# A change to a kernel

A Trainium2 kernel in raw Bass. Each change is traced through the code before it is run; then its result is given, and at the end why.

## The inputs

From the reference program:

~~~python
D_MODEL = 1024
BATCH = 1
SEQ = 256
DEPTH = 2
GRID_W = 64
CTX_LEN = 256
N_MIXERS = 3
N_MOD = 9
FFN_HIDDEN = 256 * ((8 * D_MODEL + 767) // 768)
FFN_RESIDUAL = 0.5
DN_HEAD_DIM = 128
DN_HEADS = D_MODEL // DN_HEAD_DIM
DN_CONV = 5
DN_CHUNK = 64
SWA_HEAD_DIM = 64
SWA_HEADS = D_MODEL // SWA_HEAD_DIM
SWA_KV_HEADS = SWA_HEADS // 4
WINDOW = 128
ATTN_BLOCK = 128
RET_HEADS = 4
RET_QK_DIM = D_MODEL // RET_HEADS
RET_V_DIM = 2 * RET_QK_DIM
RET_CHUNK = 128
ROPE_BASE = 10000.0
EPS = 1e-6
DEPTH_2 = 1
MEM_LEN = 256
NEG_INF = -1e30
CONV_DIM = D_MODEL
CONV_KERNEL = 31
SSD_INNER = 2 * D_MODEL
SSD_HEAD_DIM = 64
SSD_HEADS = SSD_INNER // SSD_HEAD_DIM
SSD_GROUPS = 4
SSD_STATE = 128
SSD_CONV = 4
SSD_CHUNK = 128
SSD_XBC = SSD_INNER + 2 * SSD_GROUPS * SSD_STATE
ATTN_HEADS = 16
ATTN_KV_HEADS = 4
ATTN_HEAD_DIM = 64
ATTN_DIM = ATTN_HEADS * ATTN_HEAD_DIM
ATTN_KV_DIM = ATTN_KV_HEADS * ATTN_HEAD_DIM
ATTN_WINDOW = 128
REL_BUCKETS = 32
REL_MAX_DIST = 128
XATTN_HEADS = 4
def setup_inputs(seed=0):
    out = dict(first_inputs(seed))
    for name, value in second_inputs(seed + 1).items():
        if name != "x":
            out[name + "_2"] = value
    return out
def setup_inputs(seed=0):
    import zlib
    import numpy as np
    out = dict(_drawn_inputs(seed))
    spreads = {}
    factors = {'norm_g': 5.744,
     'dn_o_gain': 8.0,
     'swa_q_gain': 8.0,
     'swa_k_gain': 8.0,
     'swa_sink': 8.0,
     'rel_table_2': 28.777,
     'norm_mix_2': 4.604,
     'gate_bias_2': 31.88,
     'conv_dw_b_2': 31.827,
     'conv_ln_g_2': 39.525,
     'conv_ln_b_2': 184.73,
     'ssd_conv_b_2': 32.759,
     'ssd_D_2': 200.0,
     'ssd_norm_g_2': 30.564,
     'attn_q_norm_2': 8.0,
     'attn_k_norm_2': 8.0,
     'attn_sinks_2': 200.0,
     'norm_xattn_2': 8.0,
     'norm_mem_2': 8.0,
     'xattn_q_norm_2': 8.0,
     'xattn_k_norm_2': 8.0,
     'norm_mlp_2': 14.176}
    for name, (base, spread) in spreads.items():
        noise = np.random.default_rng([zlib.crc32(name.encode()), seed]).standard_normal(out[name].shape)
        drawn = base * np.exp(spread * noise) if base else spread * noise
        out[name] = __import__('jax').numpy.asarray(drawn.astype(out[name].dtype))
    for name, factor in factors.items():
        out[name] = (out[name] * factor).astype(out[name].dtype)
    return out
~~~

## The kernel

This version passes the check below. Parts that the changes do not touch are left out, as marked.

~~~python
from contextlib import ExitStack
import concourse.bass as bass
from concourse import mybir
F32 = mybir.dt.float32
F32R = mybir.dt.float32r
ACT = mybir.ActivationFunctionType
ALU = mybir.AluOpType
AX_X = mybir.AxisListType.X
P = 128
D = 1024
KT = D // P
CTX, LAT = 256, 256
TOK = CTX + LAT
FFN = 2816
FT = FFN // P
EPS = 1e-6
BANK = 512
UNIT = 8
# ... lines 19 to 21 left out
CHUNKS = TOK // P
BLK, SMALL = 32, 5
# ... lines 24 to 30 left out
    def mark(self, *names):
        self.count += 1
        for name in names:
            assert self.steps.setdefault(name, self.count) == self.count, f"two steps are called {name}"
        return self.sem, 1
    def after(self, *name):
        if name not in self.steps:
            assert not self.counted, f"nothing makes {name}"
            return self.sem, 1
        return self.sem, self.steps[name]
class Feed:
    def __init__(self, plan):
        self.base, self.source = {}, []
# ... lines 44 to 47 left out
    def unit(self, stream, tile):
        return self.base[stream] + tile // UNIT
# ... lines 50 to 75 left out
        self.PE, self.AC, self.DV, self.PO = (
            Progress(sem(name), steps.setdefault(name, {}), counted)
            for name in ("pe_done", "act_done", "dve_done", "pool_done"))
# ... lines 79 to 85 left out
        self.X = f("residual", KT, TOK)
        self.W = f("weights_landing", LANDS, 1024)
        self.WH, self.WL = (f(n, SLOTS, 1024, dtype=F32R) for n in ("weights_hi", "weights_lo"))
        self.B = [ctx.enter_context(nc.psum_tensor(f"bank{b}", [P, BANK], F32)) for b in range(4)]
        self.upper = ctx.enter_context(nc.psum_tensor("upper_banks", [P, 4 * BANK], F32))
        self.B += [self.upper[:, b * BANK:(b + 1) * BANK] for b in range(4)]
        self.C = {}
# ... lines 93 to 101 left out
        self.mod, self.scale, self.gate = f("mod", 288), f("scale", 2, 3, 16), f("gate", 2, 3, 16)
        self.rms, self.rr = f("rms", 96), f("rr", 96)
        self.region = -(-nc.sbuf_base // 32) * 32
        self.region_end = nc.sbuf_top
        self.F = Feed([(n, dram[n]) for n in STREAMS])
# ... lines 107 to 112 left out
        at = self.at
        r = lambda name, kb, *shape: at(name, int(kb * KB), *shape, dtype=F32R)
        f = lambda name, kb, *shape: at(name, int(kb * KB), *shape)
        self.n_hi, self.n_lo = r("normed_hi", 0, KT, TOK), r("normed_lo", 16, KT, TOK)
        self.work = f("norm_work", 32, KT, TOK)
        self.hid_hi, self.hid_lo = r("hidden_hi", 32, FT, TOK), r("hidden_lo", 76, FT, TOK)
        self.sqs = f("square_sums", 133, TOK)
        self.sil, self.sq = f("silus", 120, 2, TOK), f("squares", 120, 2, TOK)
# ... lines 121 to 128 left out
        self.o_hi, self.o_lo = r("dn_o_hi", 32, KT, TOK), r("dn_o_lo", 48, KT, TOK)
# ... lines 130 to 140 left out
        self.vnew, self.vnd, self.S = ([f(f"dn_{n}{d}", 120 + m + .5 * d, P) for d in range(2)] for m, n in enumerate(("vnew", "vnd", "state")))
        self.osq, self.ostat = f("dn_osq", 124, TOK), f("dn_ostat", 123, 32)
        self.rope, self.window = f("rope", 124, 2, LAT), f("window", 126, 2, TOK)
# ... lines 144 to 162 left out
        self.cme, self.st = f("ssd_cme", 10, 3, 2, P), f("ssd_st", 15, 2, P)
# ... lines 164 to 173 left out
        self.relu, self.square = f("relus", 88, 4, LAT), f("relu_squares", 92, 4, LAT)
def feed_act(k, act, limit):
    F = k.F
    while F.hi_made < limit:
        u = F.hi_made
        act.wait_ge(k.landed[u % LANDS], 16 * (u // LANDS + 1))
        if u >= SLOTS:
            act.wait_ge(*k.PE.after("unit used", u - SLOTS))
        k.nc.scalar.activation(k.WH[:, u % SLOTS, :], k.W[:, u % LANDS, :], ACT.Copy).then_inc(*k.AC.mark(("unit hi", u)))
        F.hi_made += 1
def feed_pool(k, pool, limit):
    F = k.F
# ... lines 186 to 191 left out
def three(nc, out, lhs, rhs, start, stop):
    (lh, ll), (rh, rl) = lhs, rhs
    nc.tensor.matmul(out, ll, rh, start=start, stop=False, skip_group_check=True)
    nc.tensor.matmul(out, lh, rl, start=False, stop=False, skip_group_check=True)
    return nc.tensor.matmul(out, lh, rh, start=False, stop=stop, skip_group_check=True)
def tile_parts(k, pe, stream, tile, width=P):
    per = 1024 // width
    u, at = k.F.base[stream] + tile // per, tile % per * width
    if at == 0:
        pe.wait_ge(*k.PO.after("unit lo", u))
    return k.WH[:, u % SLOTS, at:at + width], k.WL[:, u % SLOTS, at:at + width]
def linear(k, pe, st, stream, n_tiles, depth, x, tokens, freed, ready=None, first=1, beside=None, banks=4):
# ... lines 204 to 207 left out
        mm = three(nc, k.B[n % banks][:, 0:tokens], w, x(d), d == 0, d == depth - 1)
# ... lines 209 to 215 left out
    def begin(n):
        if freed(n) is not None:
            pe.wait_ge(*freed(n))
    for n in range(first):
        begin(n)
    for d in range(depth):
        if ready is not None and ready(d) is not None:
            pe.wait_ge(*ready(d))
# ... lines 224 to 228 left out
    for n in range(first, n_tiles):
        begin(n)
        for d in range(depth):
# ... lines 232 to 237 stand in the diff
    nc = k.nc
    pe.wait_ge(k.ada_landed[u], 16)
    if u >= 4 and u % 4 == 0:
# ... lines 241 to 246 left out
    mm.then_inc(*k.PE.mark(("ada acc", u)))
# ... lines 248 to 255 left out
        mm = nc.tensor.matmul(k.B[7][:, 8 * m:8 * m + 8], k.pieces[:, m * P:(m + 1) * P], k.C["sel"], start=True, stop=True)
# ... lines 257 to 269 left out
    at = slice(4 * u - 12, 4 * u + 4)
# ... lines 271 to 298 left out
    first = a if p == 0 else min(rows_until(st, p - 2) + ROW_LANDS - 1 if p >= 2 else a + ROW_LANDS - 1, b)
# ... lines 300 to 320 left out
    tokens = src.shape[-1]
# ... lines 322 to 326 left out
def stat_pe(k, pe, st, d, tokens, bank=4):
    pe.wait_ge(*k.AC.after(st, "sq", d))
    for c in range(tokens // P):
        mm = k.nc.tensor.matmul(ck(k.B[bank], c), k.sq[:, d % 2, c * P:(c + 1) * P], k.C["ones"],
                                start=d == 0 and c == 0, stop=d == KT - 1, skip_group_check=True)
    mm.then_inc(*k.PE.mark((st, "stat", d)))
def busy_pe(k, n, bank=6):
    for _ in range(n):
        k.nc.tensor.matmul(k.B[bank][:, 0:256], k.C["ident"], k.C["cond_pack"][:, 0:256], start=True, stop=True)
def sums_pe(k, pe, st, tokens):
    for last, src in ((0, k.sqs), (1, k.sq[:, (KT - 1) % 2])):
        pe.wait_ge(*(k.AC.after(st, "sq", KT - 1) if last else k.DV.after(st, "sum", KT - 2)))
        for c in range(tokens // P):
            mm = k.nc.tensor.matmul(ck(k.B[4], c), ck(src, c), k.C["ones"],
                                    start=not last and c == 0, stop=last == 1, skip_group_check=True)
        if not last and st not in QUIET:
# ... lines 343 to 345 left out
    tokens = src.shape[-1]
# ... lines 347 to 351 left out
def sums_dve(k, dve, st, d, tokens):
    dve.wait_ge(*k.AC.after(st, "sq", d))
    if d >= 2:
        dve.wait_ge(*k.DV.after(st, "sum", d - 1))
    s = k.sqs[:, 0:tokens]
    k.nc.vector.tensor_tensor(s, s, k.sq[:, d % 2, 0:tokens], ALU.add).then_inc(*k.DV.mark((st, "sum", d)))
def rms_act(k, act, st, tokens, bank=4):
    act.wait_ge(*k.PE.after(st, "stat", KT - 1))
    n = tokens // P
    sums = k.B[bank][:].rearrange("p (c t) -> p c t", t=P)[:, 0:n, 0]
    k.nc.scalar.activation(k.rms[:, 0:n], sums, ACT.Sqrt, scale=1.0 / D, bias=k.C["eps"]).then_inc(*k.AC.mark((st, "rms")))
QUIET = ("norm00", "norm xattn")
def spread_pe(k, pe, st, tokens, bank=5):
    if st not in QUIET:
        busy_pe(k, 1)
    pe.wait_ge(*k.DV.after(st, "r"))
    for c in range(tokens // P):
        mm = k.nc.tensor.transpose(k.B[bank][:, c * P:(c + 1) * P], k.rr[:, c:c + 1].to_broadcast([P, P]), k.C["ident"])
    mm.then_inc(*k.PE.mark((st, "spread")))
    if st not in QUIET:
        busy_pe(k, BUSY[tokens])
BUSY = {TOK: 7, LAT: 4}
def norm_act(k, act, st, work, hi, parts):
    for d in range(KT):
        for n, (a, b, scale, shift) in enumerate(parts):
            act.wait_ge(*k.DV.after(st, "scaled", d, n))
            k.nc.scalar.activation(hi(d)[:, a:b], work(d)[:, a:b], ACT.Identity,
                                   bias=shift(d) if shift else 0.0).then_inc(*k.AC.mark((st, "hi", d, n)))
# ... lines 380 to 383 left out
def norm_scaled_dve(k, dve, st, d, src, work, parts, bank=5):
    if d == 0:
        dve.wait_ge(*k.PE.after(st, "spread"))
    for n, (a, b, scale, shift) in enumerate(parts):
# ... lines 388 to 390 left out
    for n, (a, b, scale, shift) in enumerate(parts):
# ... lines 392 to 399 left out
        if d and st in MODULATED:
            norm_low_dve(k, dve, st, d - 1, work, hi, lo, parts)
MODULATED = ("norm00", "norm01", "norm02", "norm10", "norm11", "norm12")
def norm_ready(k, st):
    return lambda d: (k.DV if st in MODULATED else k.PO).after(st, "lo", d)
def norm_pool(k, pool, st, work, hi, lo):
    if st in MODULATED:
        pool.wait_ge(*k.DV.after(st, "lo", KT - 1))
        return
    for d in range(KT):
        pool.wait_ge(*k.AC.after(st, "hi", d, 0))
        k.nc.gpsimd.tensor_tensor(lo(d), work(d), hi(d).bitcast(F32), ALU.subtract).then_inc(*k.PO.mark((st, "lo", d)))
def modulated(k, l, n, first=0):
    col = lambda c: lambda d: k.scale[:, l, n, 2 * d + c:2 * d + c + 1]
    shift = lambda c: lambda d: k.mod[:, ((l * 9 + n * 3) * KT + d) * 2 + c:((l * 9 + n * 3) * KT + d) * 2 + c + 1]
    return [(a - first, b - first, col(c), shift(c)) for c, (a, b) in enumerate(((0, CTX), (CTX, TOK))) if b > first]
def gated(k, l, n):
# ... lines 417 to 427 stand in the diff
        p = n // 2
        feed_act(k, act, k.F.ahead(stream, max(n + 1, 2) * KT))
        if n % 2 == 0:
            act.wait_ge(*k.PE.after(st, "acc", n))
# ... lines 432 to 434 left out
        else:
            act.wait_ge(*k.DV.after(st, "raw", p))
            nc.scalar.activation(hi(p), k.sil[:, p % 2, 0:tokens], ACT.Copy).then_inc(*k.AC.mark((st, "hi", p)))
# ... lines 438 to 447 left out
        nc.vector.tensor_tensor(lo(p), s, hi(p).bitcast(F32), ALU.subtract).then_inc(*k.DV.mark((st, "lo", p)))
        if st in ROWS:
# ... lines 450 to 452 left out
def down_freed(k, up, st):
    def freed(n):
        if n >= 4:
            return k.DV.after(st, "ev", n - 4)
        return k.DV.after(up, "raw", FT - 2 + n // 2) if n % 2 else k.AC.after(up, "silu", FT - 2 + n // 2)
    return freed
def down_ready(k, up):
    return lambda d: k.DV.after(up, "lo", max(d, FT - 3)) if d in (0, FT - 2, FT - 1) else None
def out_pe(k, pe, st, stream, depth, x, tokens, freed, ready, stat=None, first=1, beside=None, late=False):
    def after(n):
        if beside is not None:
            beside(n)
    linear(k, pe, st, stream, KT, depth, x, tokens, freed, ready, first=first, beside=after)
# ... lines 466 to 479 stand in the diff
        if gate is None:
            x = k.X[:, n, first:TOK]
            nc.vector.tensor_tensor(x, x, k.B[n % 4][:, 0:tokens], ALU.add).then_inc(*k.DV.mark((st, "ev", n)))
        else:
            for c, (a, b) in enumerate(((0, CTX), (CTX, TOK))):
                if b > first:
# ... lines 486 to 491 stand in the diff
flat = lambda t: t.rearrange("p a b -> p (a b)")
ck = lambda t, c: t[:, c * P:(c + 1) * P]
# ... lines 494 to 497 left out
def delta_pe(k, pe):
    nc, st = k.nc, "dn"
    def freed(n):
        if n < 4:
            return None
        m = n - 4
        return k.AC.after(st, "abt") if m == 0 else k.DV.after(st, "conv", m - 1) if m <= QKV else k.AC.after(st, "z", m - 1 - QKV)
    def beside(n):
        g = (n - 6) // 4
        if n >= 6 and n % 4 == 2 and g < 4:
            pe.wait_ge(*k.AC.after(st, "sq", 4 * g + 3))
            if g:
                pe.wait_ge(*k.AC.after(st, "norms", g - 1))
            for j in range(4):
                mm = nc.tensor.matmul(k.B[4][block(j), :], k.C["ones"][:, 0:BLK], k.sq4[:, j, :], start=True, stop=True)
            mm.then_inc(*k.PE.mark((st, "stat", g)))
        if n == 2:
            pe.wait_ge(*k.AC.after(st, "abt"))
            for c in range(CHUNKS):
                mm = nc.tensor.transpose(k.B[5][:, c * 32:(c + 1) * 32], k.abt[0:32, c * P:(c + 1) * P], k.C["ident"][0:32, 0:32])
            mm.then_inc(*k.PE.mark((st, "ab")))
        if n == 5:
            pe.wait_ge(*k.DV.after(st, "g"))
            for d in range(2):
                g = k.dg["g"][:].rearrange("p (c d h) -> p c d h", d=2, h=8)[:, :, d, :]
                nc.tensor.matmul(k.B[5][:, 128 + d * 32:160 + d * 32], k.C["until"][:, d, :], g, start=True, stop=True)
                mm = nc.tensor.matmul(k.B[5][:, 192 + d * 32:224 + d * 32], k.C["ones"], g, start=True, stop=True)
            mm.then_inc(*k.PE.mark((st, "sums")))
        g = n - QKV - 4
        if 0 <= g < 4:
            pe.wait_ge(*k.DV.after(st, "r", g))
            if g:
                pe.wait_ge(*k.DV.after(st, "normed", 4 * g - 1))
            for j in range(4):
# ... lines 532 to 539 stand in the diff
    ab = B[5][:, 0:128].rearrange("p (x w h) -> p x w h", w=2, h=8)
    for n in range(DN_TILES):
        feed_act(k, act, k.F.ahead("w_dn", max(n + 1, 2) * KT))
        if n == 0:
            act.wait_ge(*k.PE.after(st, "acc", 0))
            nc.scalar.activation(k.abt[0:32, :], B[0][0:32, :], ACT.Copy).then_inc(*k.AC.mark((st, "abt")))
# ... lines 546 to 578 left out
def short_conv(k, dve, st, name, n, bank, y, seqs, length, taps, mid, before):
    nc = k.nc
    tokens, width = seqs * length, taps.shape[1]
# ... lines 582 to 586 left out
    last = (st, "tap", n, mid)
# ... lines 588 to 592 left out
        last = (st, name, n) if j == others[-1] else (st, "tap", n, j)
# ... lines 594 to 596 left out
    nc, st = k.nc, "dn"
    B, dg, tmp, C = k.B, k.dg, k.ab_tmp, k.C
# ... lines 599 to 636 left out
        mm = k.nc.tensor.matmul(ck(bank, c), lhs[:, c, :], rhs[:, c, :], start=True, stop=True)
# ... lines 638 to 653 left out
        mm = k.nc.tensor.matmul(bank[to, c * 64:c * 64 + 64], lhs(c), rhs(c), start=True, stop=True)
# ... lines 655 to 657 left out
        mm = k.nc.tensor.transpose(ck(bank, c), src(c), k.C["ident"])
# ... lines 659 to 675 left out
    for bank, rhs, name, d in ((k.B[6], kh, "kk", 0), (k.B[7], qh, "kq", 1)):
# ... lines 677 to 721 left out
        mm = nc.tensor.matmul(ck(k.B[2 + d], c), k.Y[d][:, c, :], k.vtok[i % 2][:, c, :], start=c == 0, stop=True,
                              skip_group_check=True)
# ... lines 724 to 754 left out
        mm = k.nc.tensor.matmul(k.B[5][:, 256 + 64 * c:320 + 64 * c], ck(k.osq, c), k.C["ones"][:, 0:64], start=True, stop=True)
# ... lines 756 to 765 left out
        levels, after = i < DN_HEADS, i + 1 < DN_HEADS
# ... lines 767 to 798 left out
    ident = k.level[:, 2 * SMALL, :].unsqueeze(1).to_broadcast([P, CHUNKS, BLK])
# ... lines 800 to 807 left out
            nc.gpsimd.tensor_copy(ad[block(b)], k.at_[p][d][block(b), :, block(b)]).then_inc(*k.PO.mark(("head", i, "ad", d, b)))
# ... lines 809 to 812 left out
        nc.gpsimd.tensor_tensor(y[:], ad[:], level_mask(k, d, 0), ALU.mult).then_inc(*k.PO.mark(("head", i, "ym", d)))
        pool.wait_ge(*k.PO.after("head", i, "ym", d))
        nc.gpsimd.tensor_tensor(y[:], ident, y[:], ALU.subtract).then_inc(*k.PO.mark(("head", i, "y0", d)))
# ... lines 816 to 819 left out
        nc.gpsimd.tensor_tensor(k.lm[d][:, s - 1], k.ad[d][:], level_mask(k, d, s), ALU.mult).then_inc(*k.PO.mark(("head", i, "lm", s, d)))
# ... lines 821 to 876 left out
    def root(i, n):
        act.wait_ge(*k.DV.after("head", i, "ostat"))
        at = slice(4 * (i + 1 - n), 4 * (i + 1))
        nc.scalar.activation(k.rms[:, at], k.ostat[:, at], ACT.Sqrt, scale=1.0 / P, bias=k.C["eps"]).then_inc(*k.AC.mark(("head", i, "rms")))
# ... lines 881 to 1057 left out
def heads_end_dve(k, dve):
# ... lines 1059 to 1063 left out
    for i in range(DN_HEADS):
        z = k.z[:, i, :]
        dve.wait_ge(*k.PE.after("head", i, "spread"))
        nc.vector.tensor_tensor(z, z, k.B[4 + i % 4][:], ALU.mult).then_inc(*k.DV.mark(("head", i, "out")))
def heads_end_pool(k, pool):
    for i in range(DN_HEADS):
        pool.wait_ge(*k.AC.after("head", i, "o hi"))
        k.nc.gpsimd.tensor_tensor(k.o_lo[:, i, :], k.z[:, i, :], k.o_hi[:, i, :].bitcast(F32),
                                  ALU.subtract).then_inc(*k.PO.mark(("head", i, "o lo")))
HEAD = 64
Q_HEADS = [h for pair in range(2) for i in range(4) for h in (8 * pair + i, 8 * pair + 4 + i)]
class Window:
    def __init__(self, k, st, q, keys, v, o, sc, pt, cols, n_tokens, first, blocks, gains, sink, streams, source):
        self.st, self.q, self.keys, self.v, (self.o_hi, self.o_lo) = st, q, keys, v, o
        self.sc, self.pt, self.cols = sc, pt, cols
# ... lines 1079 to 1084 stand in the diff
    pe.wait_ge(*k.AC.after(st, name + " sq", n))
    for c in range(chunks):
        mm = k.nc.tensor.matmul(k.B[bank][:, at + 2 * c:at + 2 * c + 2], k.sq[:, n % 2, c * P:(c + 1) * P], sel,
                                start=True, stop=True)
    mm.then_inc(*k.PE.mark((st, name + " stat", n)))
def small_spread_pe(k, pe, st, name, n, chunks, bank, col, to):
    pe.wait_ge(*k.DV.after(st, name + " r", n))
    for c in range(chunks):
        for hh in range(2):
# ... lines 1094 to 1100 stand in the diff
    def key_norm(n):
        small_stat_pe(k, pe, st, "k", n, kt, sel, 4, 8 * n)
    def key_spread(n):
# ... lines 1104 to 1120 stand in the diff
        pe.wait_ge(*k.DV.after(st, "k normed", n))
        if n:
            pe.wait_ge(*k.DV.after(st, "k roped", n - 1))
# ... lines 1124 to 1130 left out
    def beside(n):
        if n < 2:
            key_spread(n)
        if w.rope and 1 <= n < 3:
            if n == 1:
                pe.wait_ge(*k.AC.after(st, "v", kt - 1))
            turn(n - 1)
        if n >= 1:
            small_stat_pe(k, pe, st, "q", n - 1, qt, sel, 4, 16 + 4 * (n - 1))
        if n >= 2:
            q_spread(n - 2)
        if w.rope and n >= 3:
            q_turn(n - 3)
        if w.rope and n == 5:
            pe.wait_ge(*k.DV.after(st, "k roped", 1))
            band_pe(k, pe)
# ... lines 1147 to 1161 left out
def window_project_act(k, act, w):
    nc, st = k.nc, w.st
    kt, qt = w.n_tokens // P, LAT // P
    def square(name, n, tile):
        tokens = tile.shape[-1]
        if name == "k" or n >= 2:
            if name == "q" or n >= 2:
                act.wait_ge(*k.PE.after(st, name + " stat", n - 2))
        else:
            act.wait_ge(*k.PE.after(st, "k stat", n))
        act.wait_ge(*k.AC.after(*((st, "k", n) if name == "k" else (st + " q", "ev", n))))
        nc.scalar.activation(k.sq[:, n % 2, 0:tokens], tile, ACT.Square).then_inc(*k.AC.mark((st, name + " sq", n)))
    def root(name, n, at, width):
        act.wait_ge(*k.PE.after(st, name + " stat", 1 if name == "k" else n))
        scale, eps = (1.0 / HEAD, "eps") if name == "k" else (1.0, "eps_width")
        nc.scalar.activation(k.rms[:, at:at + width], k.B[4][:, at:at + width], ACT.Sqrt, scale=scale,
                             bias=k.C[eps]).then_inc(*k.AC.mark((st, name + " rms", n)))
    feed_act(k, act, k.F.ahead(w.streams[0], 2 * KT))
    for n in range(2):
        act.wait_ge(*k.PE.after(st + " k", "acc", n))
        nc.scalar.activation(w.keys[:, n, :], k.B[n][:, 0:w.n_tokens], ACT.Copy).then_inc(*k.AC.mark((st, "k", n)))
        square("k", n, w.keys[:, n, :])
    feed_act(k, act, k.F.ahead(w.streams[1], 2 * KT))
    for n in range(2):
# ... lines 1186 to 1192 stand in the diff
        nc.scalar.activation(w.q[:, n, :], k.B[n % 4][:, 0:LAT], ACT.Copy).then_inc(*k.AC.mark((st + " q", "ev", n)))
        square("q", n, w.q[:, n, :])
        if n:
# ... lines 1196 to 1199 left out
def window_project_dve(k, dve, w, fill=lambda n: None):
    nc, st, C = k.nc, w.st, k.C
    kt, qt = w.n_tokens // P, LAT // P
    def inverse(name, n, at, width):
        dve.wait_ge(*k.AC.after(st, name + " rms", n))
        nc.vector.reciprocal(k.rr[:, at:at + width], k.rms[:, at:at + width]).then_inc(*k.DV.mark((st, name + " r", n)))
    def scaled(name, n, tile, gain):
        dve.wait_ge(*k.PE.after(st, name + " spread", n))
        nc.vector.scalar_tensor_tensor(tile, tile, gain, k.B[5][:, 0:tile.shape[-1]], ALU.mult, ALU.mult).then_inc(*k.DV.mark((st, name + " normed", n)))
# ... lines 1209 to 1709 left out
    def square(j):
        act.wait_ge(*k.PO.after("ssd", "y2", j))
        if j >= 2:
            act.wait_ge(*k.PE.after("ssd", "stat", j - 2))
        nc.scalar.activation(k.sq[:, j % 2, 0:LAT], k.z2[:, j, :], ACT.Square).then_inc(*k.AC.mark(("ssd", "sq", j)))
# ... lines 1715 to 1830 left out
    def low(t):
        dve.wait_ge(*k.AC.after("ssd", "y hi", t))
        nc.vector.tensor_tensor(k.y_lo[:, t, :], k.xbc[:, t, :], k.y_hi[:, t, :].bitcast(F32), ALU.subtract).then_inc(*k.DV.mark(("ssd", "y lo", t)))
# ... lines 1834 to 2045 left out
def mlp2_pe(k, pe):
    freed = lambda n: k.DV.after("up2", "square", n - 8) if n >= 8 else None
# ... lines 2048 to 2051 left out
def mlp2_act(k, act):
    nc = k.nc
    def high(n):
        act.wait_ge(*k.DV.after("up2", "square", n))
        nc.scalar.activation(k.mh_hi[:, n, :], k.square[:, n % 4, :], ACT.Copy).then_inc(*k.AC.mark(("up2", "hi", n)))
# ... lines 2057 to 2066 left out
def mlp2_dve(k, dve):
    nc = k.nc
    def low(n):
        dve.wait_ge(*k.AC.after("up2", "hi", n))
        nc.vector.tensor_tensor(k.mh_lo[:, n, :], k.square[:, n % 4, :], k.mh_hi[:, n, :].bitcast(F32), ALU.subtract).then_inc(*k.DV.mark(("up2", "lo", n)))
# ... lines 2072 to 2080 left out
MLPS = {"mlp00": ("norm00", "up00", "down00", 0, 0, TOK, "norm01"),
# ... lines 2082 to 2084 left out
def first_norm(k, tokens):
    a = TOK - tokens
    return (lambda d: k.X[:, d, a:TOK], lambda d: k.work[:, d, 0:tokens], lambda d: k.n_hi[:, d, a:TOK], lambda d: k.n_lo[:, d, a:TOK])
# ... lines 2088 to 2091 left out
        return (lambda p: k.hid_hi[:, p, :], lambda p: k.hid_lo[:, p, :])
    return (lambda p: k.hid1_hi[:, p, :], lambda p: k.hid1_lo[:, p, :])
def mlp_pe(k, pe, st):
# ... lines 2095 to 2102 stand in the diff
    out_act(k, act, st + " down", "w_" + down, FT, tokens, stat=after)
def mlp_dve(k, dve, st):
    norm, up, down, l, n, tokens, after = MLPS[st]
# ... lines 2106 to 2108 left out
def mlp_pool(k, pool, st, between=None):
    norm, up, down, l, n, tokens, after = MLPS[st]
# ... lines 2111 to 2139 left out
def start_dve(k, dve):
    src, work, hi, lo = first_norm(k, TOK)
# ... lines 2142 to 2148 left out
    dve.wait_ge(*k.DV.after("ada scale", 0, 0))
    for d in range(KT):
        norm_scaled_dve(k, dve, "norm00", d, src, work, modulated(k, 0, 0))
        if d:
            norm_low_dve(k, dve, "norm00", d - 1, work, hi, lo, modulated(k, 0, 0))
    norm_low_dve(k, dve, "norm00", KT - 1, work, hi, lo, modulated(k, 0, 0))
def pe_program(k, pe):
# ... lines 2156 to 2174 stand in the diff
           lambda d: k.DV.after("swa", "o lo", d), stat="norm12", first=4)
    spread_pe(k, pe, "norm12", LAT)
    mlp_pe(k, pe, "mlp11")
# ... lines 2178 to 2196 left out
def norm_of_act(k, act, st, tokens, where, parts):
    src, work, hi, lo = where
    rms_act(k, act, st, tokens)
    norm_act(k, act, st, work, hi, parts)
def act_program(k, act):
    swa, attn = windows(k)
# ... lines 2203 to 2218 stand in the diff
    norm_of_act(k, act, "norm12", LAT, first_norm(k, LAT), modulated(k, 1, 2, CTX))
    mlp_act(k, act, "mlp11")
    norm_of_act(k, act, "norm mix", LAT, second_norm(k), gains_of(k, "norm_mix"))
# ... lines 2222 to 2237 left out
def norm_of_dve(k, dve, st, tokens, where, parts):
    src, work, hi, lo = where
    norm_dve(k, dve, st, src, work, hi, lo, tokens, parts)
def dve_program(k, dve):
# ... lines 2242 to 2258 stand in the diff
    norm_of_dve(k, dve, "norm12", LAT, first_norm(k, LAT), modulated(k, 1, 2, CTX))
    mlp_dve(k, dve, "mlp11")
    norm_of_dve(k, dve, "norm mix", LAT, second_norm(k), gains_of(k, "norm_mix"))
# ... lines 2262 to 2280 left out
def pool_program(k, pool):
    norm = lambda st, where: norm_pool(k, pool, st, *where[1:])
    first, lat, second = first_norm(k, TOK), first_norm(k, LAT), second_norm(k)
# ... lines 2284 to 2299 stand in the diff
    out_pool(k, pool, "w_swa_out", KT)
    norm("norm12", lat)
    mlp_pool(k, pool, "mlp11")
# ... lines 2303 to 2316 left out
def sp_program(k, sp, out):
    F, dram = k.F, k.dram
    def load(u):
        if u >= LANDS:
            sp.wait_ge(*k.PO.after("unit lo", u - LANDS))
        sp.dma_start(k.W[:, u % LANDS, :], F.source[u]).then_inc(k.landed[u % LANDS], 16)
    def level():
        sp.wait_ge(*k.DV.after("ada mod", ROWS["mlp00"][1] // KT - 1))
        sp.dma_start(k.level[:], dram["late_level"]).then_inc(k.level_landed, 16)
    def rope():
        sp.wait_ge(*k.DV.after("ada mod", ROWS["mlp10"][1] // KT - 1))
# ... lines 2328 to 2334 stand in the diff
        sp.wait_ge(*k.PE.after("attn out", "acc", KT - 1))
        sp.dma_start(k.mem[:], dram["late_mem"]).then_inc(k.mem_landed, 16)
    skew = k.nc.dram_tensor(f"skew{int(k.counted)}", [P, 16, 384], F32, kind="Internal").ap()
    late = {F.base["w_dn"] + 27: level, F.base["w_down10"] + 10: rope, F.base["w_swa_q"]: rel,
            F.base["w_swa_out"] + 4: lambda: band_rows_sp(k, sp, skew),
            F.base["w_swa_out"] + 6: lambda: band_shift_sp(k, sp, skew), F.base["w_conv_out"] + 6: mem}
    sp.dma_start(k.C["cond_pack"][:], dram["cond_pack"]).then_inc(k.cond_landed, 16)
    for u in range(2):
        ada_dma(k, sp, u)
    sp.dma_start(k.X[:], dram["tokens"]).then_inc(k.tokens_landed, 16)
# ... lines 2345 to 2377 left out
FIRST = {"w_dn": 2, "w_dn_out": 4, "w_swa_k": 2, "w_swa_out": 4, "w_glu": 4, "w_k": 2, "w_ssd_out": 4,
         "w_mix": 4, "w_xo": 4, "w_mlp_up": 4, "w_up00": 2, "w_up01": 2, "w_up10": 2, "w_up11": 2}
def pack(t, name, w):
    import numpy as np
    depth, n, first = w.shape[0] // P, w.shape[1] // P, FIRST.get(name, 1)
# ... lines 2383 to 2467 left out
def layout_second(I, c, t):
    import numpy as np
    I = {n[:-2]: (a if n in ("mem_2", "rel_table_2") else a[0]) for n, a in I.items() if n.endswith("_2")}
# ... lines 2471 to 2515 left out
~~~

## The check

Each version is built for the chip and then run in the instruction-level simulator with its race detector on. The run must end, and the outputs must be finite and agree with the reference within bounds. A version can fail by a data race, a semaphore race, a deadlock, NaN or inf, wrong values, a read of memory that it has not written, or a refusal by the build. The simulator fills memory that was never written with NaN and refuses most reads of bytes that still belong to an earlier tile. The race detector takes semaphore waits and drains, with what follows from them, as order. Queue order serves between TensorE's matmuls and transposes, except in the row-tile case below; on another engine it does not order a compute instruction's write after an earlier compute instruction's read, whatever the distance. It also counts as data races, when nothing orders them, two engines on one PSUM bank and 32-partition quadrant, reads included; two matmuls from different row tiles of one tiling mode into one bank and quadrant; and two Pool instructions in which different Q7 cores both read or both write the same 16 partitions, the cores being counted from each operand's start partition. A wait on an engine's compute instruction covers its earlier compute instructions. Most reads of SBUF or PSUM bytes last written under another tensor's name are refused, padding included.

## Change 1, to the kernel above

~~~diff
--- before.py
+++ after.py
@@ -232,6 +232,188 @@
             one(n, d)
         if beside is not None:
             beside(n)
+def half_tokens(c):
+    return slice(c * CTX, (c + 1) * CTX)
+def linear_halves(k, pe, st, stream, n_tiles, depth, x, freed, norm, beside=None):
+    nc = k.nc
+    def part(n, d, c):
+        t = d * 2 + n if n < 2 else n * depth + d
+        w = tile_parts(k, pe, stream, t)
+        mm = three(nc, k.B[n][:, half_tokens(c)], w, [a[:, half_tokens(c)] for a in x(d)], d == 0 and c == 0, d == depth - 1)
+        names = []
+        if c and t % UNIT == UNIT - 1:
+            names.append(("unit used", k.F.unit(stream, t)))
+        if c and d == depth - 1:
+            names.append((st, "acc", n))
+        if names:
+            mm.then_inc(*k.PE.mark(*names))
+    def begin(n):
+        if freed(n) is not None:
+            pe.wait_ge(*freed(n))
+    begin(0)
+    begin(1)
+    for d in range(depth):
+        pe.wait_ge(*k.DV.after(norm, "lo", d, 0))
+        part(0, d, 0)
+        part(1, d, 0)
+        if d == SUMS_AT:
+            half_sums_pe(k, pe, norm, 1)
+    half_spread_pe(k, pe, norm, 1)
+    for n in range(2, 4):
+        begin(n)
+        for d in range(depth):
+            part(n, d, 0)
+    for d in range(depth):
+        pe.wait_ge(*k.DV.after(norm, "lo", d, 1))
+        part(0, d, 1)
+        part(1, d, 1)
+    for n in range(2, 4):
+        for d in range(depth):
+            part(n, d, 1)
+    if beside is not None:
+        for n in range(4):
+            beside(n)
+    for n in range(4, n_tiles):
+        begin(n)
+        for d in range(depth):
+            t = n * depth + d
+            mm = three(nc, k.B[n % 4][:], tile_parts(k, pe, stream, t), x(d), d == 0, d == depth - 1)
+            names = []
+            if t % UNIT == UNIT - 1:
+                names.append(("unit used", k.F.unit(stream, t)))
+            if d == depth - 1:
+                names.append((st, "acc", n))
+            if names:
+                mm.then_inc(*k.PE.mark(*names))
+        if beside is not None:
+            beside(n)
+SUMS_AT = 3
+LATE = {"norm01": (KT - 1,), "norm02": (KT - 2, KT - 1), "norm10": (KT - 1,), "norm11": (KT - 1,)}
+def half_sums_pe(k, pe, norm, c):
+    late = LATE[norm]
+    pe.wait_ge(*k.DV.after(norm, "sum", late[0] - 1))
+    for n in (None,) + late:
+        if n is not None:
+            pe.wait_ge(*k.AC.after(norm, "sq", n, c))
+        src = k.sqs if n is None else k.sq[:, n % 2]
+        for at in (2 * c, 2 * c + 1):
+            mm = k.nc.tensor.matmul(ck(k.B[4], at), ck(src, at), k.C["ones"], start=n is None and at == 0, stop=n == KT - 1,
+                                    skip_group_check=True)
+    mm.then_inc(*k.PE.mark((norm, "stat", c)))
+def half_spread_pe(k, pe, norm, c):
+    pe.wait_ge(*k.DV.after(norm, "r", c))
+    if c:
+        pe.wait_ge(*k.DV.after(norm, "scaled", KT - 1, 0))
+    for at in (2 * c, 2 * c + 1):
+        mm = k.nc.tensor.transpose(ck(k.B[5], at), k.rr[:, at:at + 1].to_broadcast([P, P]), k.C["ident"])
+    mm.then_inc(*k.PE.mark((norm, "spread", c)))
+def out_halves_pe(k, pe, st, stream, depth, x, freed, ready, norm, first=1):
+    late = LATE[norm]
+    linear(k, pe, st, stream, late[0], depth, x, TOK, freed, ready, first=first)
+    split = -(late[0] * depth) % UNIT if len(late) == 1 else 0
+    early, rest = range(split), range(split, depth)
+    order = [(n, c, d) for c in range(2) for n in late for d in early]
+    front = [(n, 0, d) for n in late for d in rest]
+    back = [(n, 1, d) for n in late for d in rest]
+    pe.wait_ge(*freed(late[0]))
+    for n, c, d in order + front:
+        if c == 1 and d == 0:
+            pe.wait_ge(*k.DV.after(st, "ev", late[0] - 1))
+        late_part(k, pe, st, stream, depth, x, norm, n, c, d)
+    for at, (n, c, d) in enumerate(back):
+        if at == 5:
+            half_sums_pe(k, pe, norm, 0)
+        if at == 9:
+            half_spread_pe(k, pe, norm, 0)
+        if len(late) > 1 and at == 0:
+            pe.wait_ge(*freed(late[1]))
+        late_part(k, pe, st, stream, depth, x, norm, n, c, d)
+def late_part(k, pe, st, stream, depth, x, norm, n, c, d):
+    t = n * depth + d
+    w = tile_parts(k, pe, stream, t)
+    mm = three(k.nc, late_bank(k, norm, n, c), w, [a[:, half_tokens(c)] for a in x(d)], d == 0 and n == LATE[norm][0], d == depth - 1)
+    names = []
+    if c and t % UNIT == UNIT - 1:
+        names.append(("unit used", k.F.unit(stream, t)))
+    if d == depth - 1:
+        names.append((st, "acc", n, c))
+    if names:
+        mm.then_inc(*k.PE.mark(*names))
+def late_act(k, act, norm, stream, parts):
+    late, base = LATE[norm], k.F.base[stream]
+    rms = lambda c: slice(2 * c, 2 * c + 2)
+    def square(n, c):
+        act.wait_ge(*k.DV.after(norm, "ev", n, c))
+        if c == 0:
+            act.wait_ge(*k.DV.after(norm, "sum", n - 2))
+        k.nc.scalar.activation(k.sq[:, n % 2, half_tokens(c)], k.X[:, n, half_tokens(c)], ACT.Square).then_inc(*k.AC.mark((norm, "sq", n, c)))
+    def root(c):
+        act.wait_ge(*k.PE.after(norm, "stat", c))
+        sums = k.B[4][:].rearrange("p (c t) -> p c t", t=P)[:, rms(c), 0]
+        k.nc.scalar.activation(k.rms[:, rms(c)], sums, ACT.Sqrt, scale=1.0 / D, bias=k.C["eps"]).then_inc(*k.AC.mark((norm, "rms", c)))
+    def high(d, c):
+        act.wait_ge(*k.DV.after(norm, "scaled", d, c))
+        k.nc.scalar.activation(k.n_hi[:, d, half_tokens(c)], scaled_at(k, d), ACT.Identity,
+                               bias=parts[c][3](d)).then_inc(*k.AC.mark((norm, "hi", d, c)))
+    feed_act(k, act, base + 2)
+    k.nc.scalar.activation(k.rms[:, 95:96], k.C["eps"], ACT.Sqrt)
+    for n in late:
+        square(n, 0)
+    root(0)
+    feed_act(k, act, base + 3)
+    for d in range(KT):
+        if d == 4:
+            for n in late:
+                square(n, 1)
+        if d == KT - 1:
+            root(1)
+        high(d, 0)
+    feed_act(k, act, base + 4)
+    for d in range(KT):
+        high(d, 1)
+def scaled_at(k, d):
+    return k.B[6 + d % 2][:, 0:CTX]
+def late_bank(k, norm, n, c):
+    late = LATE[norm]
+    if len(late) == 1:
+        return k.B[3 - c][:, half_tokens(c)]
+    return k.B[2 + c][:, half_tokens(n - late[0])]
+def late_dve(k, dve, st, norm, gate, parts):
+    nc, late = k.nc, LATE[norm]
+    def evict(n, c):
+        dve.wait_ge(*k.PE.after(st, "acc", n, c))
+        x = k.X[:, n, half_tokens(c)]
+        nc.vector.scalar_tensor_tensor(x, late_bank(k, norm, n, c), gate(n, c), x, ALU.mult,
+                                       ALU.add).then_inc(*k.DV.mark((norm, "ev", n, c)))
+    def inverse(c):
+        dve.wait_ge(*k.AC.after(norm, "rms", c))
+        r = slice(2 * c, 2 * c + 2)
+        nc.vector.reciprocal(k.rr[:, r], k.rms[:, r]).then_inc(*k.DV.mark((norm, "r", c)))
+    def scaled(d, c):
+        if d == 0:
+            dve.wait_ge(*k.PE.after(norm, "spread", c))
+        if c or d >= 2:
+            dve.wait_ge(*k.DV.after(norm, "lo", (d - 2) % KT, c if d >= 2 else 0))
+        nc.vector.scalar_tensor_tensor(scaled_at(k, d), k.X[:, d, half_tokens(c)], parts[c][2](d), k.B[5][:, half_tokens(c)], ALU.mult,
+                                       ALU.mult).then_inc(*k.DV.mark((norm, "scaled", d, c)))
+    def low(d, c):
+        dve.wait_ge(*k.AC.after(norm, "hi", d, c))
+        nc.vector.scalar_tensor_tensor(k.n_lo[:, d, half_tokens(c)], scaled_at(k, d), parts[c][3](d),
+                                       k.n_hi[:, d, half_tokens(c)].bitcast(F32), ALU.add, ALU.subtract).then_inc(*k.DV.mark((norm, "lo", d, c)))
+    for n in late:
+        evict(n, 0)
+    inverse(0)
+    for c in range(2):
+        scaled(0, c)
+        for d in range(KT):
+            if d + 1 < KT:
+                scaled(d + 1, c)
+            low(d, c)
+            if c == 0 and d == 2:
+                for n in late:
+                    evict(n, 1)
+            if c == 0 and d == 6:
+                inverse(1)
 def ada_dma(k, eng, u):
     eng.dma_start(k.ada[u][:], k.dram["w_ada"][u]).then_inc(k.ada_landed[u], 16)
 def ada_pe(k, pe, u):
@@ -417,11 +599,14 @@
     return lambda d, c: k.gate[:, l, n, 2 * d + c:2 * d + c + 1]
 def up_freed(k, st):
     return lambda n: None if n < 4 else (k.DV.after(st, "raw", (n - 4) // 2) if n % 2 else k.AC.after(st, "silu", (n - 4) // 2))
-def up_pe(k, pe, st, stream, x, tokens, ready):
+def up_pe(k, pe, st, stream, x, tokens):
     def beside(n):
         if n == 0 and st in ROWS:
             rows_pe(k, pe, st)
-    linear(k, pe, st, stream, 2 * FT, KT, x, tokens, up_freed(k, st), ready, first=2, beside=beside)
+    if MLPS[st][0] in LATE:
+        linear_halves(k, pe, st, stream, 2 * FT, KT, x, up_freed(k, st), MLPS[st][0], beside)
+    else:
+        linear(k, pe, st, stream, 2 * FT, KT, x, tokens, up_freed(k, st), norm_ready(k, MLPS[st][0]), first=2, beside=beside)
 def up_act(k, act, st, stream, tokens, hi):
     nc = k.nc
     for n in range(2 * FT):
@@ -466,14 +651,15 @@
     if stat and not late:
         sums_pe(k, pe, stat, tokens)
 def out_act(k, act, st, stream, depth, tokens, stat=None, first=1):
-    for n in range(KT):
+    for n in range(LATE[stat][0] if stat in LATE else KT):
         feed_act(k, act, k.F.ahead(stream, max(n + 1, first) * depth) - (1 if n == KT - 1 else 0))
         if stat:
             sums_act(k, act, stat, n, k.X[:, n, TOK - tokens:TOK], k.DV.after(st, "ev", n))
 def out_dve(k, dve, st, tokens, gate=None, stat=None):
     nc = k.nc
     first = TOK - tokens
-    for n in range(KT):
+    tiles = LATE[stat][0] if stat in LATE else KT
+    for n in range(tiles):
         if stat and n >= 2:
             sums_dve(k, dve, stat, n - 1, tokens)
         dve.wait_ge(*k.PE.after(st, "acc", n))
@@ -486,6 +672,8 @@
                     x = k.X[:, n, a:b]
                     nc.vector.scalar_tensor_tensor(x, k.B[n % 4][:, a - first:b - first], gate(n, c), x, ALU.mult,
                                                    ALU.add).then_inc(*k.DV.mark(*([(st, "ev", n)] if c else [])))
+    if stat in LATE:
+        sums_dve(k, dve, stat, tiles - 1, tokens)
 def out_pool(k, pool, stream, depth):
     feed_pool(k, pool, k.F.ahead(stream, KT * depth) - 1)
 QKV, DN_TILES = 24, 33
@@ -532,8 +720,7 @@
                 pick = k.C["ident"][block(j), j * BLK:j * BLK + 1].to_broadcast([BLK, P])
                 mm = nc.tensor.matmul(k.B[4 + j][:], pick, k.norms[block(j), g, :], start=True, stop=True)
             mm.then_inc(*k.PE.mark((st, "spread", g)))
-    linear(k, pe, st, "w_dn", DN_TILES, KT, lambda d: (k.n_hi[:, d, :], k.n_lo[:, d, :]), TOK, freed,
-           norm_ready(k, "norm01"), first=2, beside=beside)
+    linear_halves(k, pe, st, "w_dn", DN_TILES, KT, lambda d: (k.n_hi[:, d, :], k.n_lo[:, d, :]), freed, "norm01", beside)
 def delta_act(k, act):
     nc, st = k.nc, "dn"
     B, dg, tmp = k.B, k.dg, k.ab_tmp
@@ -1079,6 +1266,7 @@
         self.n_tokens, self.first, self.blocks = n_tokens, first, blocks
         self.gains, self.sink, self.streams, self.x = gains, sink, streams, source
         self.rope = st == "swa"
+        self.vbank = 2 if self.rope else 6
 def small_stat_pe(k, pe, st, name, n, chunks, sel, bank, at):
     if name == "q":
         pe.wait_ge(*(k.AC.after(st, "q rms", n - 1) if n else k.AC.after(st, "k rms", 1)))
@@ -1094,7 +1282,7 @@
             r = k.rr[:, col + 2 * c + hh:col + 2 * c + hh + 1].to_broadcast([P, HEAD])
             mm = k.nc.tensor.matmul(half(k.B[bank], hh)[:, to + c * P:to + (c + 1) * P], r, k.C["ident"], start=True, stop=True)
     mm.then_inc(*k.PE.mark((st, name + " spread", n)))
-def window_project_pe(k, pe, w, ready, before):
+def window_project_pe(k, pe, w, norm, before):
     nc, st, x = k.nc, w.st, w.x
     kt, qt = w.n_tokens // P, LAT // P
     sel = k.C["sel64"]
@@ -1104,17 +1292,39 @@
         if n:
             pe.wait_ge(*k.DV.after(st, "k normed", n - 1))
         small_spread_pe(k, pe, st, "k", n, kt, 5, 8 * n, 0)
-    linear(k, pe, st + " k", w.streams[0], 2, KT, lambda d: [t[:, d, 0:w.n_tokens] for t in x], w.n_tokens,
-           before, ready, first=2)
-    if not w.rope:
+    def value(d, chunks, last):
+        wv = tile_parts(k, pe, w.streams[1], d, 256)
+        for c in chunks:
+            mm = three(nc, k.B[w.vbank + c // 2][:, c % 2 * 256:c % 2 * 256 + 256], [t[:, d, c * P:(c + 1) * P] for t in x], wv,
+                       d == 0 and c % 2 == 0, d == KT - 1)
+        if last and d % 4 == 3:
+            mm.then_inc(*k.PE.mark(("unit used", k.F.base[w.streams[1]] + d // 4), *([(st, "v")] if d == KT - 1 else [])))
+    if w.rope:
+        for c in range(2):
+            for d in range(KT):
+                pe.wait_ge(*k.DV.after(norm, "lo", d, c))
+                for n in range(2):
+                    mm = three(nc, k.B[n][:, half_tokens(c)], tile_parts(k, pe, w.streams[0], 2 * d + n),
+                               [t[:, d, half_tokens(c)] for t in x], d == 0 and c == 0, d == KT - 1)
+                    names = []
+                    if c and (2 * d + n) % UNIT == UNIT - 1:
+                        names.append(("unit used", k.F.unit(w.streams[0], 2 * d + n)))
+                    if c and d == KT - 1:
+                        names.append((st + " k", "acc", n))
+                    if names:
+                        mm.then_inc(*k.PE.mark(*names))
+                if c == 0 and d == SUMS_AT:
+                    half_sums_pe(k, pe, norm, 1)
+            if c == 0:
+                half_spread_pe(k, pe, norm, 1)
+            for d in range(KT):
+                value(d, (2 * c, 2 * c + 1), c)
+    else:
+        linear(k, pe, st + " k", w.streams[0], 2, KT, lambda d: [t[:, d, 0:w.n_tokens] for t in x], w.n_tokens,
+               before, first=2)
         pe.wait_ge(*k.DV.after("conv", 3))
-    for d in range(KT):
-        wv = tile_parts(k, pe, w.streams[1], d, 256)
-        for c in range(kt):
-            mm = three(nc, k.B[6 + c // 2][:, c % 2 * 256:c % 2 * 256 + 256], [t[:, d, c * P:(c + 1) * P] for t in x], wv,
-                       d == 0 and c % 2 == 0, d == KT - 1)
-        if d % 4 == 3:
-            mm.then_inc(*k.PE.mark(("unit used", k.F.base[w.streams[1]] + d // 4), *([(st, "v")] if d == KT - 1 else [])))
+        for d in range(KT):
+            value(d, range(kt), True)
     for n in range(2):
         key_norm(n)
     def turn(n):
@@ -1186,7 +1396,7 @@
         root("k", n, 8 * n, 2 * kt)
     for c in range(kt):
         act.wait_ge(*k.PE.after(st, "v"))
-        nc.scalar.activation(w.v[:, c, :], k.B[6 + c // 2][:, c % 2 * 256:c % 2 * 256 + 256], ACT.Copy).then_inc(*k.AC.mark((st, "v", c)))
+        nc.scalar.activation(w.v[:, c, :], k.B[w.vbank + c // 2][:, c % 2 * 256:c % 2 * 256 + 256], ACT.Copy).then_inc(*k.AC.mark((st, "v", c)))
     for n in range(KT):
         feed_act(k, act, k.F.ahead(w.streams[2], (n + 1) * KT))
         act.wait_ge(*k.PE.after(st + " q", "acc", n))
@@ -2095,8 +2305,12 @@
     norm, up, down, l, n, tokens, after = MLPS[st]
     a = TOK - tokens
     hi, lo = hidden(k, tokens)
-    up_pe(k, pe, st, "w_" + up, lambda d: (k.n_hi[:, d, a:TOK], k.n_lo[:, d, a:TOK]), tokens, norm_ready(k, norm))
-    out_pe(k, pe, st + " down", "w_" + down, FT, lambda d: (hi(d), lo(d)), tokens, down_freed(k, st, st + " down"), down_ready(k, st), stat=after)
+    up_pe(k, pe, st, "w_" + up, lambda d: (k.n_hi[:, d, a:TOK], k.n_lo[:, d, a:TOK]), tokens)
+    rest = ("w_" + down, FT, lambda d: (hi(d), lo(d)))
+    if after in LATE:
+        out_halves_pe(k, pe, st + " down", *rest, down_freed(k, st, st + " down"), down_ready(k, st), after)
+    else:
+        out_pe(k, pe, st + " down", *rest, tokens, down_freed(k, st, st + " down"), down_ready(k, st), stat=after)
 def mlp_act(k, act, st):
     norm, up, down, l, n, tokens, after = MLPS[st]
     up_act(k, act, st, "w_" + up, tokens, hidden(k, tokens)[0])
@@ -2156,19 +2370,15 @@
     swa, attn = windows(k)
     start_pe(k, pe)
     mlp_pe(k, pe, "mlp00")
-    spread_pe(k, pe, "norm01", TOK)
     pe.wait_ge(k.pack_landed, 16)
     delta_pe(k, pe)
     heads_pe(k, pe)
     heads_end_pe(k, pe)
-    out_pe(k, pe, "dn out", "w_dn_out", KT, lambda d: (k.o_hi[:, d, :], k.o_lo[:, d, :]), TOK,
-           lambda n: k.DV.after("dn out", "ev", n - 4) if n >= 4 else None, lambda d: k.PO.after("head", d, "o lo"), stat="norm02", first=4)
-    spread_pe(k, pe, "norm02", TOK)
+    out_halves_pe(k, pe, "dn out", "w_dn_out", KT, lambda d: (k.o_hi[:, d, :], k.o_lo[:, d, :]),
+                  lambda n: k.DV.after("dn out", "ev", n - 4) if n >= 4 else None, lambda d: k.PO.after("head", d, "o lo"), "norm02", first=4)
     mlp_pe(k, pe, "mlp01")
-    spread_pe(k, pe, "norm10", TOK)
     mlp_pe(k, pe, "mlp10")
-    spread_pe(k, pe, "norm11", TOK)
-    window_project_pe(k, pe, swa, norm_ready(k, "norm11"), lambda n: None)
+    window_project_pe(k, pe, swa, "norm11", lambda n: k.AC.after("swa", "v", 2 * n - 3))
     window_heads_pe(k, pe, swa)
     out_pe(k, pe, "swa out", "w_swa_out", KT, lambda d: (k.o1_hi[:, d, :], k.o1_lo[:, d, :]), LAT,
            lambda n: k.DV.after("swa out", "ev", n - 4) if n >= 4 else k.DV.after("swa", "max", KT - 1, n),
@@ -2203,16 +2413,16 @@
     start_act(k, act)
     norm_act(k, act, "norm00", *first_norm(k, TOK)[1:3], modulated(k, 0, 0))
     mlp_act(k, act, "mlp00")
-    norm_of_act(k, act, "norm01", TOK, first_norm(k, TOK), modulated(k, 0, 1))
+    late_act(k, act, "norm01", "w_dn", modulated(k, 0, 1))
     act.wait_ge(k.pack_landed, 16)
     delta_act(k, act)
     heads_act(k, act)
     out_act(k, act, "dn out", "w_dn_out", KT, TOK, stat="norm02", first=4)
-    norm_of_act(k, act, "norm02", TOK, first_norm(k, TOK), modulated(k, 0, 2))
+    late_act(k, act, "norm02", "w_up01", modulated(k, 0, 2))
     mlp_act(k, act, "mlp01")
-    norm_of_act(k, act, "norm10", TOK, first_norm(k, TOK), modulated(k, 1, 0))
+    late_act(k, act, "norm10", "w_up10", modulated(k, 1, 0))
     mlp_act(k, act, "mlp10")
-    norm_of_act(k, act, "norm11", TOK, first_norm(k, TOK), modulated(k, 1, 1))
+    late_act(k, act, "norm11", "w_swa_k", modulated(k, 1, 1))
     window_project_act(k, act, swa)
     window_heads_act(k, act, swa)
     out_act(k, act, "swa out", "w_swa_out", KT, LAT, stat="norm12", first=4)
@@ -2242,17 +2452,17 @@
     swa, attn = windows(k)
     start_dve(k, dve)
     mlp_dve(k, dve, "mlp00")
-    norm_of_dve(k, dve, "norm01", TOK, first_norm(k, TOK), modulated(k, 0, 1))
+    late_dve(k, dve, "mlp00 down", "norm01", gated(k, 0, 0), modulated(k, 0, 1))
     dve.wait_ge(k.pack_landed, 16)
     delta_dve(k, dve)
     heads_dve(k, dve)
     heads_end_dve(k, dve)
     out_dve(k, dve, "dn out", TOK, gated(k, 0, 1), "norm02")
-    norm_of_dve(k, dve, "norm02", TOK, first_norm(k, TOK), modulated(k, 0, 2))
+    late_dve(k, dve, "dn out", "norm02", gated(k, 0, 1), modulated(k, 0, 2))
     mlp_dve(k, dve, "mlp01")
-    norm_of_dve(k, dve, "norm10", TOK, first_norm(k, TOK), modulated(k, 1, 0))
+    late_dve(k, dve, "mlp01 down", "norm10", gated(k, 0, 2), modulated(k, 1, 0))
     mlp_dve(k, dve, "mlp10")
-    norm_of_dve(k, dve, "norm11", TOK, first_norm(k, TOK), modulated(k, 1, 1))
+    late_dve(k, dve, "mlp10 down", "norm11", gated(k, 1, 0), modulated(k, 1, 1))
     window_project_dve(k, dve, swa)
     window_heads_dve(k, dve, swa, swa_mask(k))
     out_dve(k, dve, "swa out", LAT, gated(k, 1, 1), "norm12")
@@ -2284,16 +2494,12 @@
     feed_pool(k, pool, LANDS)
     norm("norm00", first)
     mlp_pool(k, pool, "mlp00")
-    norm("norm01", first)
     feed_pool(k, pool, k.F.ahead("w_dn", DN_TILES * KT))
     heads_pool(k, pool)
     heads_end_pool(k, pool)
     out_pool(k, pool, "w_dn_out", KT)
-    norm("norm02", first)
     mlp_pool(k, pool, "mlp01")
-    norm("norm10", first)
     mlp_pool(k, pool, "mlp10")
-    norm("norm11", first)
     for stream in ("w_swa_k", "w_swa_v"):
         feed_pool(k, pool, k.F.ahead(stream, 2 * KT))
     feed_pool(k, pool, k.F.ahead("w_swa_q", KT * KT))
@@ -2328,7 +2534,7 @@
         sp.dma_start(k.rope[:], dram["late_rope"]).then_inc(k.rope_landed, 16)
         sp.dma_start(k.window[:], dram["late_window"]).then_inc(k.rope_landed, 16)
     def rel():
-        sp.wait_ge(*k.DV.after("mlp10 down", "ev", KT - 1))
+        sp.wait_ge(*k.DV.after("norm11", "ev", KT - 1, 1))
         for t, name in ((k.bucket[0:BUCKETS, :], "late_bucket"), (k.rel[0:BUCKETS, :], "late_rel_table")):
             sp.dma_start(t, dram[name]).then_inc(k.rel_landed, 16)
     def mem():
~~~

### Trace

1. The diff, hunk by hunk.
- `linear_halves`: tiles 0 to 3 go to `B[0..3]` in two token halves of 256 columns; later tiles use whole banks.
- `half_sums_pe`, `half_spread_pe`: `B[4]` and `B[5]` by half, from `sqs`, `sq`, `rr`.
- `out_halves_pe`, `late_part`, `late_bank`: the last output tile (7), or tiles 6 and 7 for `norm02`, by half in banks 2 and 3.
- `late_act`, `late_dve`: squares, roots, eviction and scaling, with scratch in `B[6]`, `B[7]` columns 0:256.
- `up_pe`, `delta_pe`: call `linear_halves`.
- `out_act`, `out_dve`: stop at `LATE[stat][0]`; one more `sums_dve`.
- `window_project_pe/act`: `vbank` 2 for swa; k and v by halves.
- `mlp_pe` and the programs: old norm and spread calls removed; `rel` waits on `("norm11","ev",7,1)`.

2. Does a half start destroy the other half in `linear_halves`? `d == 0 and c == 0` starts bank n once. That clears the bank's bits. The c=1, d=0 matmul has no start and finds columns 256:512 clear, so it overwrites, as the Trainium skill's PSUM page states. `acc` is marked only when c is 1, so no reader enters during the second half. Closed.

3. Weight units in `linear_halves`. Tiles 0 and 1 take t=0..15 (two units), tile 2 t=16..23, tile 3 t=24..31. Four units are held until c=1 passes t=7, 15, 23, 31. `late_act` feeds `base + 2`, `+3`, `+4`. The value of `SLOTS` is left out; four or more slots suffice by this pattern, and nothing printed contradicts that.

4. Single late tile, depth 22. The tile starts at t=154, so `split = -154 % 8 = 6`. The early part runs d=0..5 for c=0 and c=1; t=159 releases unit 19 at c=1. Front runs d=6..21 at c=0, back the same at c=1. Banks are `B[3 - c]`: c=0 in bank 3, c=1 in bank 2. Bank 3 waits `freed(7)`, which is ev 3. Bank 2 held tile 6, and `if c == 1 and d == 0` waits for ev 6. DVE's `evict(7,0)` reads bank 3 while PE writes bank 2. No shared bank; this arrangement holds.

5. Is there a cycle around sums and spread? In back, position 5 waits `sq(7,0)`, which ACT issues before `root(0)`. Position 9 waits `r(0)`, which waits `rms(0)`, which waits `stat(0)` from position 5. The feed to `base + 3` follows `root(0)`. `evict(7,1)` comes after `low(2,0)`. PE's second sums come after `lo(3,0)`; `root(1)` precedes `high(7,0)`; `half_spread_pe(1)` waits `scaled(7,0)`, which DVE issues before `inverse(1)`. The printed waits form no ring.

6. Scratch in banks 6 and 7. `scaled(d,c)` writes bank 6 + d%2. ACT reads it in `high`, DVE in `low` after waiting for `hi`. `scaled(2,0)` waits `lo(0,0)`; `scaled(0,1)` waits `lo(6,0)`. `scaled(d+1)` is in the other bank while ACT reads bank d%2. Both engines alternate without meeting.

7. Statistics. `out_dve` with `norm01` reaches sum 5 at n=6, then adds sum 6; `half_sums_pe` adds `sqs` and tile 7. With `norm02` the sum ends at 5 and tiles 6 and 7 are added. Each tile counts once. `square(n,0)` waits sum n-2, which frees `sq[n % 2]`. `half_sums_pe(1)` writes bank 4 only after `lo(3,0)`, hence after `root(0)` has read it.

8. Two late tiles: `norm02`, `dn out`, depth 8. `linear` does tiles 0..5. `split` is 0, so `order` is empty. `front = [(n, 0, d) for n in late for d in rest]` gives (6,0,0)..(6,0,7), then (7,0,0)..(7,0,7). `late_bank` returns `k.B[2 + c][:, half_tokens(n - late[0])]`: tile 6, c=0 is bank 2 columns 0:256; tile 7, c=0 is bank 2 columns 256:512. Start is only on n=6, d=0, so accumulation bits are right. `freed(6)` waits ev 2 for bank 2, `freed(7)` ev 3 for bank 3.

9. Who reads bank 2, and when? `late_part` marks `(st, "acc", n, c)` at `d == depth - 1` of each tile, so `("dn out","acc",6,0)` is on the eighth triple, before tile 7's c=0 matmuls. `late_dve` begins `for n in late: evict(n, 0)`. Its only wait for n=6 is `dve.wait_ge(*k.PE.after(st, "acc", n, c))` with n=6, c=0. The instruction reads bank 2, columns 0:256, all 128 partitions.

10. Does anything hold PE back from (7,0,0) until that eviction is done, or DVE back until acc (7,0)? Between (6,0,7) and (7,0,0) PE runs `late_part` alone. Its waits are on `"unit lo"` in `tile_parts`, made by Pool, and the `c == 1` wait does not apply. The unit there is 6*8/8+1 = 7 of the stream. Pool's feed does not follow an eviction not yet reached: `ev(6,0)` is waited on only by ACT's `square(6,0)`, which sits after `feed_act(k, act, base + 2)`, beyond unit 7. On DVE the earlier `sums_dve` for tile 5 waits only ACT's square of 5. Neither side is ordered.

11. So 24 TensorE matmuls write bank 2, columns 256:512, unordered with a VectorE read of the same bank in all four quadrants. Disjoint columns do not help: the Trainium skill's PSUM page says collisions go by bank and quadrant, reads included. The same happens in back: (7,1,d) writes bank 3 after acc (6,1), while `evict(6,1)` reads bank 3.

12. Remaining places. Swa values: chunks 0,1 in bank 2 and 2,3 in bank 3, with `(st,"v")` marked only on the last half, so ACT reads nothing early. Bank 2 was emptied by `evict(7,1)`, ahead of `lo(7,0)`, which PE awaits. `before` gives v 1 and v 3 for q tiles 2 and 3; its call site is left out. The preload into `rms[:, 95:96]` touches no column used by the printed norms.

13. Weighing. The waits show no cycle and the arithmetic is consistent. The missing order between `evict(6,0)` and tile 7's c=0 matmuls holds on every schedule and is met at `norm02`, before its equivalent in bank 3. The forecast is a data race through a PSUM bank conflict.

Verdict before the run: it fails with a data race (chance of passing: 5 in 100).

### Result

The version failed with a data race.

~~~text
PsumBankConflict: PSUM bank conflict (core 0): DVE READ(bank2) and the earlier PE WRITE(bank2) both use PSUM bank 2, partitions 0-31, and nothing orders them: the earlier instruction is PE instruction #6003 and engine DVE is only synchronized with PE instructions through #5984.
Prior Instruction I-15055 :  PE Matmult out=[dt.float32@bank2_set+256:[[512, 128], [1, 256]]] in=[dt.float32r@dn_o_hi_84_set+3072:[[4096, 128], [1, 256]], dt.float32r@weights_lo_set+2816:[[4096, 128], [1, 128]]] start_tensor_calc=False stop_tensor_calc=False tile_size=(128, 128) tile_position=(0, 0) 
Current Instruction I-30755 : DVE TensorScalarPtr wait:S[pe_done]>=616 out=[dt.float32@residual_set+3072:[[4096, 128], [1, 256]]] in=[dt.float32@bank2_set:[[512, 128], [1, 256]], dt.float32@gate_set+28:[[96, 128], [1, 1]], dt.float32@residual_set+3072:[[4096, 128], [1, 256]]] op0=AluOpType.mult reverse0=False op1=AluOpType.add reverse1=False apply_transpose=False is_tensor_scalar_addr=False is_scalar_tensor_tensor=True is_tensor_tensor_scan=False negate_second_output=False  update:S[dve_done]++1
~~~

## Trying a fix

Steps 9 to 11 found it: I-30755 is `evict(6,0)`, covered through #5984, acc (6,0); I-15055, #6003, is nineteen matmuls later, tile 7's d=6, at `bank2_set+256`. Each eviction must wait for its bank's last tile; bank 3's equivalent needs the same.

~~~diff
--- before.py
+++ after.py
@@ -382,5 +382,5 @@
     nc, late = k.nc, LATE[norm]
     def evict(n, c):
-        dve.wait_ge(*k.PE.after(st, "acc", n, c))
+        dve.wait_ge(*k.PE.after(st, "acc", late[-1], c))
         x = k.X[:, n, half_tokens(c)]
         nc.vector.scalar_tensor_tensor(x, late_bank(k, norm, n, c), gate(n, c), x, ALU.mult,
~~~

Both reads of bank 2 now follow acc (7,0), and both reads of bank 3 follow acc (7,1); a single late tile keeps its wait. PE reaches acc (7,0) before the sums wait for squares, and acc (7,1) needs only the first half's statistics, so no ring appears. The remaining risk is a second fault in code after `norm02`, which the stopped run never reached, above all the left-out caller lines of the window projection. Chance of passing: 77 in 100.

The patched version passed the check.

The run confirms the cure in the simulator; the patched version was not run on a chip. The new wait gives the shared bank the order that it lacked, and a single late tile keeps its old wait. The "must" above is too strict for bank 2: tile 7's matmuls there could instead have waited for `evict(6,0)`. What it gives up is the eviction of tile 6 beside tile 7's matmuls of the same half. No run tested the bank 3 pair alone. The printed code shows no further eviction to mend.

## Why change 1 failed

Two engines on one bank and quadrant, with no order between them, conflict, reads included; the check counts this as a data race, and the Trainium skill's PSUM page adds that disjoint columns do not help. On a chip the result can be harmed where the two accesses meet: the page gives `PSUM_COLLISION` and mostly wrong data for the reader. How often the streams meet here was not measured on a chip. Before change 1, `n % 4` put tiles 6 and 7 in separate banks.

The trace in hindsight. Steps 8 to 11 decided it, with the right banks, tiles and engines.

One false statement, in step 10: `sums_dve` for tile 5 "waits only ACT's square of 5". For `d >= 2` it also waits `k.DV.after(st, "sum", d - 1)`, here sum 4. That does not order PE, so the finding stands.

Step 11's second conflict, (7,1,d) against `evict(6,1)` in bank 3, is real by the code, but no run reported it. Position 8 precedes the spread that `evict(6,1)` depends on, so the 7 triples after it, 21 matmuls, are unordered. The patched version does not have it, since that eviction waits for acc (7,1).

Step 3 left `SLOTS` open. The message settles it: a row of `weights_lo` has 4096 elements, which is four slots of 1024, as many as that step's pattern needs. The swa call site of `before` in step 12 stays unprinted; the patched version clears it in the simulator only.

To carry over. When a change packs two output tiles into the same quadrants of one PSUM bank, check that each eviction is ordered against every matmul into that bank, not just after its own tile's accumulation: either the eviction waits for the later tile's last matmul, or the later tile's matmuls wait for the eviction.
